# A change to a kernel

A Trainium2 kernel in Tile for eight cores. Each change is traced through the code before it is run; then its result is given, and at the end why.

## The inputs

From the reference program:

~~~python
D_MODEL = 1024
BATCH = 1
SEQ = 256
DEPTH = 1
MEM_LEN = 256
EPS = 1e-6
NEG_INF = -1e30
BIG = 1e30
GLA_HEADS = 4
GLA_DK = 64
GLA_DV = 128
GLA_RANK = 16
GLA_TAU = 16.0
GLA_CHUNK = 64
NSA_HEADS = 8
NSA_KV_GROUPS = 2
NSA_HPG = NSA_HEADS // NSA_KV_GROUPS
NSA_DH = 64
CMP_BLOCK = 32
CMP_STRIDE = 16
CMP_HIDDEN = 128
SLC_BLOCK = 64
SLC_TOPK = 16
WINDOW = 512
Q_BLOCK = 128
REL_BUCKETS = 32
REL_MAX_DIST = 2048
XA_HEADS = 4
XA_DH = D_MODEL // XA_HEADS
PEER_HEADS = 8
PEER_NKEYS = 128
PEER_EXPERTS = PEER_NKEYS * PEER_NKEYS
PEER_TOPK = 16
PEER_DKEY = 128
PEER_TOKEN_CHUNK = 128
IN_SIZES = (GLA_HEADS * GLA_DK, GLA_HEADS * GLA_DK, GLA_HEADS * GLA_DV, GLA_HEADS * GLA_DV, GLA_RANK,
            NSA_HEADS * NSA_DH,
            NSA_KV_GROUPS * NSA_DH, NSA_KV_GROUPS * NSA_DH,
            NSA_KV_GROUPS * NSA_DH, NSA_KV_GROUPS * NSA_DH,
            NSA_KV_GROUPS * NSA_DH, NSA_KV_GROUPS * NSA_DH,
            NSA_HEADS * 3)
IN_COLS = sum(IN_SIZES)
~~~

## The kernel

This version passes the check below. Parts that the changes do not touch are left out, as marked.

~~~python
import math
import numpy as np
import concourse.bass as bass
from concourse import mybir
F32 = mybir.dt.float32
F16 = mybir.dt.float16
BF16 = mybir.dt.bfloat16
U8 = mybir.dt.uint8
U32 = mybir.dt.uint32
ALU = mybir.AluOpType
ACT = mybir.ActivationFunctionType
AX = mybir.AxisListType
GROUPS = [list(range(8))]
# ... lines 14 to 27 left out
def _constants():
# ... lines 29 to 46 left out
    oh = np.zeros((33, 512), np.float32)
# ... lines 48 to 50 left out
    oh = oh.astype(ml_dtypes.bfloat16)
# ... lines 52 to 57 left out
def kernel(tc, ins, outs, debug=None):
# ... lines 59 to 63 left out
    t_oh = nc.inline_tensor(c_oh, name="k_oh")
    rdram = nc.dram_tensor("r_bounce", [1, 512], BF16)
    pid = nc.sync.partition_id()
    gpid = nc.gpsimd.partition_id()
    dma = nc.sync.dma_start
    gdma = nc.gpsimd.dma_start
# ... lines 70 to 78 left out
    ):
        def ps(dt=F32):
            n = 512 if dt == F32 else 1024
            return psp.tile([128, n], dt, name="bank", tag="bank")
        def dump(name, ap, shape):
            if debug is not None:
# ... lines 85 to 87 left out
        def evac(out_ap, in_ap):
            _flip[0] ^= 1
            if _flip[0]:
                nc.vector.tensor_copy(out=out_ap, in_=in_ap)
            else:
                nc.scalar.copy(out=out_ap, in_=in_ap)
# ... lines 94 to 118 stand in the diff
        idb = ka[:, 256:512].bitcast(BF16)
        jb = ka[:, 512:768].bitcast(BF16)
# ... lines 121 to 123 left out
        any31 = k32[:, 144:145]
        iota = kb[:, 0:256].bitcast(BF16)
        selm = kb[:, 256:384].bitcast(BF16)
        maskt = kb[:, 384:640]
        eps = cst.tile([128, 1], F32, name="eps")
        nc.vector.memset(eps[:], 1e-6)
        w_in = ins["w_in"][0].rearrange("(k p) c -> p k c", p=128)
        wt = sh.tile([128, 8, 464], BF16, name="wt", offset=0)
        wn = sh.tile([128, 8, 323], BF16, name="wn", offset=9472)
        hd64 = (pid // 2) * 64
        own = pid % 2
        gp = pid // 4
# ... lines 136 to 138 left out
        def seg(dst, off):
            dma(out=dst, in_=w_in[:, :, bass.ds(off, dst.shape[2])])
        def seg2(dst, src, i):
            for s_ in range(src.shape[2]):
                dma(out=dst[:, :, s_, :], in_=src[:, :, s_, bass.ds(i, 1), :].squeeze(2))
        two = lambda a: a.rearrange("p k (s c) -> p k s c", s=2)
        seg2(two(wt[:, :, 0:128]), wqk, pid // 2)
        dma(out=wt[:, :, 320:336], in_=w_in[:, :, 1536:1552])
        seg(wt[:, :, 128:192], pid * 64 + 1552)
        seg2(two(wt[:, :, 192:320]), wkv6[:, :, 2:5:2], gp)
        seg2(two(wt[:, :, 336:464]), wkv6[:, :, 0:2], gp)
        wnv = wn[:, :, 0:128].rearrange("p k (s c) -> p k s c", s=2)
        seg2(wnv, wvr, pid)
        seg2(two(wn[:, :, 192:320]), wkv6[:, :, 3:6:2], gp)
        seg(wn[:, :, 128:192], hd64 * 2 + (1 - own) * 64 + 512)
        seg(wn[:, :, 320:323], pid * 3 + 2832)
        ghd64 = (gpid // 2) * 64
        gown = gpid % 2
        gw2 = cst.tile([16, 64], BF16, name="gw2")
# ... lines 158 to 196 stand in the diff
            for t in range(2):
                gdma(out=xq[32 * j + 16 * t:32 * j + 16 * t + 16, :],
                     in_=xown[bass.ds(gpid, 1), t, :, 256 * j:256 * j + 256])
        gf = cst.tile([128, 256], BF16, name="gf")
# ... lines 201 to 220 stand in the diff
        def load_up(prior):
            for b in range(4):
                d = dma(out=ups[b // 2][:, 4 * (b % 2):4 * (b % 2) + 4], in_=upr[:, 4 * b:4 * b + 4])
                after(d, prior)
        iotax = cst.tile([128, 128, 8], BF16, name="iotax")
        nc.gpsimd.tensor_copy(out=iotax[:], in_=iota.unsqueeze(2).to_broadcast([128, 128, 8]))
        iotak = cst.tile([128, 16, 16], BF16, name="iotak")
        nc.gpsimd.tensor_copy(out=iotak[:], in_=iota16.unsqueeze(2).to_broadcast([128, 16, 16]))
        def rstd_from(ms, out_ap, scale=1.0):
            l = tmp.tile([128, 2], F32, name="lnt")
# ... lines 231 to 241 stand in the diff
            for t in range(2):
                nc.vector.tensor_scalar(out=hn[:, t], in0=src[:, t, :], scalar1=rs[:, t:t + 1], scalar2=None, op0=ALU.mult)
            for kk in range(2):
                p = ps(F16)
                for k in range(4):
                    for t in range(2):
                        c = 4 * kk + k
                        blk = hn[:, t, c:1024:8] if interleaved else hn[:, t, c * 128:c * 128 + 128]
                        nc.tensor.transpose(p[:, k * 256 + t * 128:k * 256 + t * 128 + 128], blk, id16)
# ... lines 251 to 263 stand in the diff
                nc.tensor.matmul(p[0:c1 - c0, 0:256], lhsT=wt[:, k, c0:c1], rhs=hnT[:, k, :], start=(k == 0), stop=(k == 7))
            return p
        p = projT(256, 336)
# ... lines 267 to 269 left out
        nc.scalar.copy(out=kwT[:], in_=p[0:64, 0:256])
        p = projT(0, 128)
# ... lines 272 to 308 stand in the diff
        nc.vector.tensor_copy(out=gbf[:], in_=gb[:])
        az = tmp.tile([64, 256], F32, name="az", bufs=1)
        nc.scalar.activation(az[:], p[0:64, 0:256], ACT.Abs, bias=gbf[:])
        zz = wk.tile([64, 256], F32, name="zz", tag="zz")
        nc.vector.tensor_scalar(out=zz[:], in0=p[0:64, 0:256], scalar1=gbf[:], scalar2=0.0, op0=ALU.add, op1=ALU.min)
        nc.scalar.activation(az[:], az[:], ACT.Exp, scale=-1.0)
        nc.scalar.activation(az[:], az[:], ACT.Ln, bias=1.0)
        nc.vector.tensor_tensor(out=zz[:], in0=zz[:], in1=az[:], op=ALU.subtract)
        bT = wk.tile([64, 256], F32, name="bT", tag="bT")
# ... lines 318 to 323 stand in the diff
        fr = tmp.tile([64, 3, 256], F32, name="fr", bufs=1)
        for n, L in enumerate(HALF):
# ... lines 326 to 331 stand in the diff
        for t in range(2):
            nk = 128 * (t + 1)
            qs = nqT[:, 128 * t:128 * t + 128]
            pS = ps()
            for n, (kT, _, _) in enumerate(kinds):
                o = pS[:, 256 * n:256 * n + nk]
                nc.tensor.matmul(o, lhsT=jb, rhs=hank[:, 128 - 128 * t:256], start=(n == 0), stop=False, skip_group_check=True)
                nc.tensor.matmul(o, lhsT=qs, rhs=kT[:, 0:nk], start=False, stop=True, skip_group_check=True)
            nm = tmp.tile([128, 2], F32, name="nm")
            nc.vector.tensor_reduce(out=nm[:], in_=pS[:].rearrange("p (a b) -> p a b", a=2)[:, :, 0:nk], axis=AX.X, op=ALU.max, negate=True)
# ... lines 342 to 346 left out
        def centred(eng, out, blk, refpos):
            bv = bT[:].rearrange("p (n b) -> p n b", b=blk)
            eng.tensor_tensor(out=out.rearrange("p (n b) -> p n b", b=blk), in0=bv,
                              in1=bv[:, :, refpos:refpos + 1].to_broadcast([64, 256 // blk, blk]), op=ALU.subtract)
        dd = tmp.tile([64, 256], F32, name="dd", bufs=1)
        ed = tmp.tile([64, 2, 256], F32, name="ed", bufs=1)
        centred(nc.gpsimd, dd[:], 32, 16)
        for n, L in enumerate(HALF):
            nb = 128 // L
            hv = lambda a_: a_.rearrange("p (b h l) -> p b h l", h=2, l=L)
            bv, dv = hv(bT[:]), hv(d3[:, n])
            ref = bv[:, :, 0, L - 1:L].to_broadcast([64, nb, L])
# ... lines 359 to 367 stand in the diff
        nc.tensor.matmul(p[:, 0:128], lhsT=fr[:, 0, 0:128], rhs=fr[:, 0, 128:256], start=True, stop=True)
        nc.scalar.copy(out=at[:, 2, :], in_=p[:, 0:128])
        p = ps()
        zrow = cst.tile([1, 256], F16, name="zrow")
        nc.gpsimd.memset(zrow[:], 0.0)
        nc.tensor.matmul(p[:, 0:256], lhsT=zrow[:, 0:128], rhs=zrow[:], start=True, stop=False, skip_group_check=True)
        def block(s0, t0, L, lhs, rhs, tile):
            o = 128 * tile
            nc.tensor.matmul(p[s0:s0 + L, o + t0:o + t0 + L], lhsT=lhs[:, o + s0:o + s0 + L], rhs=rhs[:, o + t0:o + t0 + L],
                             start=False, stop=True, skip_group_check=True)
# ... lines 378 to 387 left out
        for t in range(2):
            pe = pes[t]
            pT = ps(F16)
            for n in range(2):
                for kt in range(t + 1):
                    nc.tensor.transpose(pT[:, (2 * n + kt) * 128:(2 * n + kt) * 128 + 128], pe[:, n, 128 * kt:128 * kt + 128], id16)
            pts = tmp.tile([128, 2, 2, 128], F16, name="pts")
            nc.vector.tensor_copy(out=pts[:, :, 0:t + 1, :], in_=pT[:, 0:512].rearrange("p (a b c) -> p a b c", a=2, b=2)[:, :, 0:t + 1, :])
            ptss.append(pts)
# ... lines 397 to 404 stand in the diff
        for t in range(2):
            p = ps()
            pairs = ((0, 0),) if t == 0 else ((2, 0), (1, 1))
            for n, (a, tk) in enumerate(pairs):
                nc.tensor.matmul(p[:, 0:192], lhsT=at[:, a, :], rhs=v16[:, tk, 0:192], start=(n == 0), stop=(n == len(pairs) - 1))
            ss = tmp.tile([128, 1], F32, name="gss")
            jk = tmp.tile([128, 128], F32, name="gjk", bufs=1)
            nc.scalar.activation(jk[:].rearrange("p (a b) -> p a b", a=2), p[:, 0:256].rearrange("p (a b) -> p a b", a=2)[:, :, 0:64], ACT.Square, accum_out=ss[:])
            rs = tmp.tile([128, 1], F32, name="grs")
            rstd_from(ss[:], rs[:], 1.0 / 128)
            nc.vector.scalar_tensor_tensor(out=o_sb[:, t, 0:64], in0=p[:, 0:64], scalar=rs[:], in1=silu[:, t, :], op0=ALU.mult, op1=ALU.mult)
# ... lines 416 to 422 stand in the diff
        xx = tmp.tile([128, 2, 15], F32, name="cxx")
        nc.vector.tensor_tensor(out=xx[:], in0=ca[:, :, 0:15], in1=ca[:, :, 15:16].to_broadcast([128, 2, 15]), op=ALU.add)
        u = tmp.tile([128, 2, 15], F32, name="cu")
        nc.vector.tensor_tensor(out=u[:], in0=xx[:], in1=xx[:], op=ALU.mult)
# ... lines 427 to 434 stand in the diff
        nc.tensor.matmul(p[0:64, 0:15], lhsT=cw2[:, 0, :], rhs=cg[:, 0], start=True, stop=True)
        kcT = wk.tile([64, 15], F16, name="kcT")
        nc.vector.tensor_copy(out=kcT[:], in_=p[0:64, 0:15])
        p = ps()
        nc.tensor.matmul(p[0:15, 0:64], lhsT=cg[:, 1], rhs=cw2[:, 1, :], start=True, stop=True)
        vcm = wk.tile([15, 64], F16, name="vcm")
        nc.scalar.copy(out=vcm[:], in_=p[0:15, 0:64])
        pC = ps()
# ... lines 443 to 453 left out
        nc.vector.reciprocal(out=gl[:], in_=lall[:])
        nc.vector.tensor_tensor(out=gl[:], in0=gl[:], in1=gates[:], op=ALU.mult)
        pT = ps(F16)
# ... lines 457 to 459 left out
        nc.scalar.copy(out=ptc[:], in_=pT[0:15, 0:256])
        for t in range(2):
            pts = ptss[t]
            pO = ps()
            for n, (_, vo, _) in enumerate(kinds):
                for kt in range(t + 1):
                    nc.tensor.matmul(pO[:, 64 * n:64 * n + 64], lhsT=pts[:, n, kt, :], rhs=v16[:, kt, vo:vo + 64],
                                     start=(n == 0 and kt == 0), stop=(kt == t), skip_group_check=True)
            nc.tensor.matmul(pO[:, 128:192], lhsT=ptc[:, 128 * t:128 * t + 128], rhs=vcm[:], start=False, stop=True, skip_group_check=True)
            acc = tmp.tile([128, 64], F32, name="nacc")
# ... lines 470 to 491 stand in the diff
            with tc.collective(replica_groups=GROUPS, shared_outs=[dst], sems=1) as cc:
                inc = cc.remote_dma_broadcast_einops(dst, src, remote_sem=cc.sems[0], rearrange=pat)
                cc.wait_inc(cc.sems[0], inc, acquire=[dst])
        _dn = [0]
        def down_evac(i, o, p):
            if i >= 4:
                evac(o, p)
            else:
# ... lines 500 to 507 stand in the diff
                    for k in range(8):
# ... lines 509 to 517 stand in the diff
        for h in range(8):
# ... lines 519 to 538 stand in the diff
                for j in range(4):
                    nc.tensor.matmul(p[32 * j:32 * j + 32, 0:256], lhsT=lhs_of(k), rhs=w[:, k, 256 * j:256 * j + 256],
                                     start=(k == 0), stop=(k == 7))
            return p
        def local_rstd(h, nm):
            ss = tmp.tile([128, 1], F32, name="lss")
            jk = tmp.tile([128, 256], F32, name="ljk", bufs=1)
            nc.scalar.activation(jk[:], h[:], ACT.Square, accum_out=ss[:])
# ... lines 547 to 553 stand in the diff
            for q in range(2):
                nc.tensor.transpose(p[:, 128 * q:128 * q + 128], src[:, 128 * q:128 * q + 128], id16)
            pv = p[:, 0:256].rearrange("p (q j t) -> p q j t", q=2, j=4)
            if gi is None:
                nc.vector.tensor_copy(out=dst[:], in_=p[:, 0:256].rearrange("p (q c) -> p q c", q=2))
            else:
# ... lines 560 to 572 stand in the diff
        nc.vector.tensor_scalar(out=q16[:], in0=p[:, 0:256], scalar1=rs[:], scalar2=1.0 / 16.0, op0=ALU.mult, op1=ALU.mult)
        qT = wk.tile([128, 2, 128], F16, name="qT", tag="ksT")
        transpose_local(q16, qT)
        pS = ps()
        for q in range(2):
            for h in range(4):
                nc.tensor.matmul(pS[32 * h:32 * h + 32, 0:256], lhsT=qT[:, q, 32 * h:32 * h + 32], rhs=kvall[:, 2 * h + q, 0:256],
                                 start=(q == 0), stop=(q == 1))
        nm = tmp.tile([128, 1], F32, name="xnm")
        nc.vector.tensor_reduce(out=nm[:], in_=pS[:, 0:256], axis=AX.X, op=ALU.max, negate=True)
# ... lines 583 to 585 left out
        nc.vector.reciprocal(out=l[:], in_=l[:])
        pn = wk.tile([128, 256], F16, name="xpn", tag="xpn")
        nc.vector.tensor_scalar(out=pn[:], in0=pe[:], scalar1=l[:], scalar2=None, op0=ALU.mult)
        pnT = wk.tile([128, 2, 128], F16, name="xpnT", tag="xpnT")
        transpose_local(pn, pnT)
        pA = ps()
        for cidx in range(8):
            h = cidx // 2
            for mc in range(2):
                nc.tensor.matmul(pA[:, 32 * cidx:32 * cidx + 32], lhsT=kvall[:, cidx, 256 + 128 * mc:384 + 128 * mc],
                                 rhs=pnT[:, mc, 32 * h:32 * h + 32], start=(cidx == 0 and mc == 0), stop=(mc == 1), skip_group_check=True)
        xoT = wk.tile([128, 8, 32], F16, name="xoT")
# ... lines 598 to 609 stand in the diff
            i = h2[32 * j:32 * j + 32, :]
            r = rs[32 * j:32 * j + 32, :]
            if j % 2:
                nc.scalar.mul(o, i, r)
            else:
                nc.vector.tensor_scalar(out=o, in0=i, scalar1=r, scalar2=None, op0=ALU.mult)
        hall = sh.tile([32, 8, 1024], F16, name="hall", offset=0)
        allgather(hall[:], hsend[:], "R p c -> S p R c")
# ... lines 618 to 624 stand in the diff
        scores = []
        for q in range(2):
            p = ps()
# ... lines 628 to 630 left out
            nc.scalar.copy(out=s[:], in_=p[:, 0:256].rearrange("p (a b) -> p a b", a=2))
            scores.append(s)
        hT = sh.tile([128, 8, 256], F16, name="hT", offset=49152)
        for k in range(8):
# ... lines 635 to 643 stand in the diff
                for k in range(8):
# ... lines 645 to 650 stand in the diff
            v = tmp.tile([128, 2, 16], F32, name="sv")
            ix = tmp.tile([128, 2, 16], U32, name="six")
# ... lines 653 to 680 left out
            nc.vector.tensor_tensor(out=eq[:], in0=iotak[:].unsqueeze(1).to_broadcast([128, 2, 16, 16]),
                                    in1=abf[:].unsqueeze(2).to_broadcast([128, 2, 16, 16]), op=ALU.is_equal)
            eng.tensor_tensor(out=eq[:], in0=eq[:], in1=ixf[:].unsqueeze(3).to_broadcast([128, 2, 16, 16]), op=ALU.mult)
# ... lines 684 to 690 stand in the diff
        nc.vector.tensor_tensor(out=ent[:, 2], in0=ge[:], in1=gl[:].unsqueeze(2).to_broadcast([128, 2, 16]), op=ALU.mult)
        entT = wk.tile([128, 3, 32], F32, name="entT")
# ... lines 693 to 696 left out
        for t in range(2):
            gsend = sh.tile([128, 8, 16, 16], BF16, name="gsend%d" % t, offset=16384 + 4096 * t)
            for half in range(2):
                c = 2 * t + half
                ohs = stg.tile([128, 2, 1024], BF16, name="dst")
# ... lines 702 to 709 left out
                else:
                    nc.vector.tensor_tensor(out=ov[:, 0], in0=ov[:, 0], in1=per_t(2), op=ALU.mult)
                for b in range(2):
                    p = ps()
                    for tt in range(4):
                        nc.tensor.matmul(p[:, 128 * tt:128 * tt + 128], lhsT=ov[:, 1, :, 4 * b + tt], rhs=ov[:, 0, :, 4 * b + tt],
                                         start=(tt == 0), stop=(tt == 3), skip_group_check=True)
                    o = gsend[:].rearrange("p c i t -> p (c i) t")[:, :, 8 * half + 4 * b:8 * half + 4 * b + 4]
                    nc.scalar.copy(out=o, in_=p[:].rearrange("p (t i) -> p i t", t=4))
            gr = sh.tile([128, 8, 16, 16], BF16, name="grecv%d" % t, offset=24576 + 4096 * t)
# ... lines 720 to 726 stand in the diff
                sl = slice(2 * ib, 2 * ib + 2)
                nc.vector.tensor_tensor(out=act[:, sl, t],
                                        in0=gel[:, sl, :].rearrange("p a (r t c) -> p a r t c", r=8, t=2)[:, :, :, t, :],
                                        in1=grecv[t][:].rearrange("p r i c -> p i r c")[:, sl], op=ALU.mult)
            py = [ps() for _ in range(2)]
            for i in range(16):
                for hf in range(2):
                    nc.tensor.matmul(py[hf][:], lhsT=act[:, i, t].rearrange("p r c -> p (r c)"), rhs=ups[i // 8][:, i % 8, 512 * hf:512 * hf + 512],
                                     start=(i == 0), stop=(i == 15))
            ysend = sh.tile([128, 1024], BF16, name="ysend%d" % t, offset=53248 + 2048 * t)
            nc.vector.tensor_copy(out=ysend[:, 0:512], in_=py[0][:])
            nc.scalar.copy(out=ysend[:, 512:1024], in_=py[1][:])
# ... lines 739 to 749 stand in the diff
        h3g = wk.tile([128, 256], F32, name="h3g", tag="bT")
        nc.vector.tensor_tensor(out=h3g[:], in0=h3[:], in1=gf[:], op=ALU.mult)
        osend = wk.tile([32, 1024], BF16, name="osend", tag="hsend")
        for j in range(4):
            sl = slice(32 * j, 32 * j + 32)
            o = osend[:, 256 * j:256 * j + 256]
            if j == 3:
                nc.scalar.mul(o, h3g[sl, :], rs[sl, :])
# ... lines 758 to 764 left out
~~~

## The check

Each version is built for the chip and then run in the instruction-level simulator with its race detector on. The run must end, and the outputs must be finite and agree with the reference within bounds. A version can fail by a data race, a semaphore race, a deadlock, NaN or inf, wrong values, a read of memory that it has not written, or a refusal by the build. The simulator fills memory that was never written with NaN and refuses most reads of bytes that still belong to an earlier tile. Tile gives a tile its slot at its first write; tiles of one tag take their slots in the order in which the code first writes them, while other ready work may be reordered; a deadlock over slots is found when the kernel is built.

## Change 1, to the kernel above

~~~diff
--- before.py
+++ after.py
@@ -94,25 +94,29 @@
         def after(inst, prior):
             tc.add_manual_dep(inst.ins, prior.ins.name,
                               mybir.DependencyInfo(mybir.DependencyClass.Sync, mybir.DependencyReason.DATA), reason="load order")
+        def follow(inst, prior):
+            tc.add_manual_dep(inst.ins, prior.ins.name,
+                              mybir.DependencyInfo(mybir.DependencyClass.NoSync, mybir.DependencyReason.DATA), reason="engine order")
         ka = cst.tile([128, 256 + 512 + 580], U8, name="ka")
         kb = cst.tile([128, 384 + 256], U8, name="kb")
         oh = cst.tile([33, 512], BF16, name="oh")
-        grow = cst.tile([24, 128], BF16, name="grow")
+        grow = cst.tile([16, 128], BF16, name="grow")
         x_sb = sh.tile([128, 2, 1024], BF16, name="x_sb", offset=26944)
         xr = ins["x"][0].rearrange("(t p) d -> p t d", p=128)
-        gains = ("norm_mix", "norm_xattn", "norm_ffn")
+        gains = ("norm_xattn", "norm_ffn")
         def gain_row(q, n):
             q(out=grow[8 * n:8 * n + 8, :], in_=ins[gains[n]][0].rearrange("(k p) -> k p", p=128))
         dma(out=x_sb[:, 0, :], in_=xr[:, 0, :])
         nc.scalar.dma_start(out=x_sb[:, 1, :], in_=xr[:, 1, :])
+        g0row = cst.tile([8, 128], BF16, name="g0row")
+        nc.scalar.dma_start(out=g0row[:], in_=ins["norm_mix"][0].rearrange("(k p) -> k p", p=128))
         nc.scalar.dma_start(out=ka[:], in_=t_a[:, :])
+        nc.scalar.dma_start(out=oh[:], in_=t_oh[:, :])
         relc = cst.tile([33, 1], BF16, name="relc")
         nc.vector.memset(relc[:], -1e30)
         gdma(out=relc[0:32, :], in_=ins["rel_bias"][:, bass.ds(gpid, 1)])
         gain_row(gdma, 0)
-        gdma(out=oh[:], in_=t_oh[:, :])
         gain_row(gdma, 1)
-        gain_row(gdma, 2)
         gmem = cst.tile([128, 8], BF16, name="gmem")
         gdma(out=gmem[:], in_=ins["norm_mem"][0].rearrange("(p k) -> p k", k=8))
         id16 = ka[:, 0:256].bitcast(F16)
@@ -158,39 +162,15 @@
         gdma(out=gw2[:], in_=ins["gla_gate_w2"][0][:, bass.ds(ghd64, 64)])
         gb = cst.tile([64, 1], BF16, name="gb")
         gdma(out=gb[:], in_=ins["gla_gate_b"][0][bass.ds(ghd64, 64)].unsqueeze(1))
-        prow = cst.tile([32, 128], BF16, name="prow")
-        gdma(out=prow[0:16, :], in_=ins["cmp_pos_k"][0].rearrange("(m l) d -> m (l d)", l=2))
-        gdma(out=prow[16:32, :], in_=ins["cmp_pos_v"][0].rearrange("(m l) d -> m (l d)", l=2))
+        prow = cst.tile([16, 256], BF16, name="prow")
+        gdma(out=prow[0:8, :], in_=ins["cmp_pos_k"][0].rearrange("(m l) d -> m (l d)", l=4))
+        gdma(out=prow[8:16, :], in_=ins["cmp_pos_v"][0].rearrange("(m l) d -> m (l d)", l=4))
         gon = cst.tile([128, 64], BF16, name="gon")
         gdma(out=gon[:], in_=ins["gla_out_norm"][0][bass.ds(gown * 64, 64)].partition_broadcast(128))
         gdma(out=kb[:], in_=t_b[:, :])
         cw2 = cst.tile([128, 2, 64], BF16, name="cw2")
         for n, nm in enumerate(("k", "v")):
             gdma(out=cw2[:, n], in_=ins[f"cmp_{nm}_w2"][0])
-        pg = ps(BF16)
-        nc.tensor.transpose(pg[:, 0:24], grow[:], idb[0:24, 0:24])
-        nc.tensor.transpose(pg[:, 32:64], prow[:], idb[0:32, 0:32])
-        gT = cst.tile([128, 4, 8], F32, name="gT")
-        nc.vector.tensor_copy(out=gT[:, 0:3], in_=pg[:, 0:24].rearrange("p (a b) -> p a b", a=3))
-        nc.gpsimd.tensor_copy(out=gT[:, 3], in_=gmem[:])
-        posT = cst.tile([128, 2, 16], F16, name="posT")
-        nc.vector.tensor_copy(out=posT[:], in_=pg[:, 32:64].rearrange("p (a b) -> p a b", a=2))
-        pr = ps()
-        nc.tensor.matmul(pr[0:1, :], lhsT=relc[:], rhs=oh[:], start=True, stop=True)
-        rrow = cst.tile([1, 512], BF16, name="rrow")
-        nc.vector.tensor_copy(out=rrow[:], in_=pr[0:1, :])
-        dma(out=rdram[:, :], in_=rrow[:])
-        mem_sb = sh.tile([128, 2, 1024], BF16, name="mem_sb", offset=31040)
-        dma(out=mem_sb[:], in_=ins["mem"][0].rearrange("(t p) d -> p t d", p=128))
-        wkv = sh.tile([128, 2, 8, 128], BF16, name="wkv", offset=22848)
-        dma(out=wkv[:, 0], in_=ins["xa_wk"][0].rearrange("(p k) c -> p k c", k=8))
-        dma(out=wkv[:, 1], in_=ins["xa_wv"][0].rearrange("(p k) c -> p k c", k=8))
-        hank = cst.tile([128, 384], BF16, name="hank")
-        hsrc = bass.AP(tensor=rdram[:, :].tensor, offset=0, ap=[[1, 128], [1, 384]])
-        dma(out=hank[:], in_=hsrc)
-        cw1 = sh.tile([128, 2, 16, 128], BF16, name="cw1", offset=14656)
-        for n, nm in enumerate(("k", "v")):
-            dma(out=cw1[:, n], in_=ins[f"cmp_{nm}_w1"][0].rearrange("(m p) h -> p m h", p=128))
         xq = wk.tile([128, 256], BF16, name="xq")
         xown = ins["x"][0].rearrange("(t r p) d -> r t p d", t=2, p=16)
         for j in range(4):
@@ -201,20 +181,15 @@
         for j in range(4):
             gdma(out=gf[32 * j:32 * j + 32, :], in_=ins["norm_final"][256 * j:256 * j + 256].partition_broadcast(32))
         skn = wk.tile([128, 16, 64], BF16, name="skn")
-        dma(out=skn[:], in_=ins["peer_subkeys"][0].rearrange("h f k d -> k (h f) d"))
         dn = ins["peer_down"][0].rearrange("(i p) d -> p i d", p=128)
         dstage = {}
         def down_load(b):
             dst = stg.tile([128, 2, 1024], BF16, name="dst")
-            dma(out=dst[:], in_=dn[:, 2 * b:2 * b + 2])
             dstage[b] = dst
-        for b in range(4):
-            down_load(b)
-        wout = wts.tile([128, 8, 1024], BF16, name="wout", offset=0)
-        for h in range(2):
-            dma(out=wout[64 * h:64 * h + 64], in_=ins["w_out"][0][512 * h:512 * h + 512].rearrange("(r p) c -> p r c", p=64))
+            return dma(out=dst[:], in_=dn[:, 2 * b:2 * b + 2])
+        wo2 = wts.tile([128, 1024], BF16, name="wo2", offset=0)
         xwq = wts.tile([128, 8, 1024], BF16, name="xwq", offset=16384)
-        dma(out=xwq[:], in_=ins["xa_wq"][0].rearrange("(k p) c -> p k c", p=128))
+        xwqr = ins["xa_wq"][0].rearrange("(k p) c -> p k c", p=128)
         downT = wts.tile([128, 8, 16, 128], BF16, name="downT", offset=32768)
         ups = [wts.tile([128, 8, 1024], BF16, name="up%d" % n, offset=16384 * n) for n in range(2)]
         upr = ins["peer_up"][0].rearrange("(i p) d -> p i d", p=128)
@@ -231,11 +206,13 @@
             n = ms.shape[1]
             nc.scalar.activation(l[:, 0:n], ms, ACT.Ln, bias=eps[:], scale=scale)
             nc.scalar.activation(out_ap, l[:, 0:n], ACT.Exp, scale=-0.5)
-        def norm_T(src, gi, dst, interleaved=False):
+        def norm_T(src, gi, dst, interleaved=False, behind=None):
             ss = tmp.tile([128, 2], F32, name="ss2")
             junk = sh.tile([128, 1024], F32, name="junk", offset=49248)
             for t in range(2):
-                nc.scalar.activation(junk[:], src[:, t, :], ACT.Square, accum_out=ss[:, t:t + 1])
+                sq = nc.scalar.activation(junk[:], src[:, t, :], ACT.Square, accum_out=ss[:, t:t + 1])
+                if behind is not None:
+                    follow(sq, behind)
             rs = tmp.tile([128, 2], F32, name="rs2")
             rstd_from(ss[:], rs[:], 1.0 / 1024)
             hn = sh.tile([128, 2, 1024], F16, name="hn", offset=53344)
@@ -251,13 +228,50 @@
                 for k in range(4):
                     o = dst[:, 4 * kk + k, :]
                     i = p[:, k * 256:k * 256 + 256]
-                    g = gT[:, gi, 4 * kk + k:4 * kk + k + 1]
+                    g = gi[:, 4 * kk + k:4 * kk + k + 1]
                     if k % 2:
                         nc.scalar.mul(o, i, g)
                     else:
                         nc.vector.tensor_scalar(out=o, in0=i, scalar1=g, scalar2=None, op0=ALU.mult)
+        g0T = cst.tile([128, 8], F32, name="g0T")
+        gT = cst.tile([128, 3, 8], F32, name="gT")
+        pg = ps(BF16)
+        nc.tensor.transpose(pg[:, 0:8], g0row[:], idb[0:8, 0:8])
+        nc.vector.tensor_copy(out=g0T[:], in_=pg[:, 0:8])
         hnT = sh.tile([128, 8, 256], F16, name="hnT", offset=35136)
-        norm_T(x_sb, 0, hnT)
+        norm_T(x_sb, g0T, hnT)
+        pr = ps()
+        nc.tensor.matmul(pr[0:1, :], lhsT=relc[:], rhs=oh[:], start=True, stop=True)
+        rrow = cst.tile([1, 512], BF16, name="rrow")
+        nc.scalar.copy(out=rrow[:], in_=pr[0:1, :])
+        dma(out=rdram[:, :], in_=rrow[:])
+        hank = cst.tile([128, 384], BF16, name="hank")
+        hsrc = bass.AP(tensor=rdram[:, :].tensor, offset=0, ap=[[1, 128], [1, 384]])
+        dma(out=hank[:], in_=hsrc)
+        cw1 = sh.tile([128, 2, 8, 2, 128], BF16, name="cw1", offset=14656)
+        for n, nm in enumerate(("k", "v")):
+            dma(out=cw1[:, n], in_=ins[f"cmp_{nm}_w1"][0].rearrange("(m p t) h -> p m t h", p=128, t=2))
+        mem_sb = sh.tile([128, 2, 1024], BF16, name="mem_sb", offset=31040)
+        dma(out=mem_sb[:], in_=ins["mem"][0].rearrange("(t p) d -> p t d", p=128))
+        wkv = sh.tile([128, 2, 8, 128], BF16, name="wkv", offset=22848)
+        dma(out=wkv[:, 0], in_=ins["xa_wk"][0].rearrange("(p k) c -> p k c", k=8))
+        dma(out=wkv[:, 1], in_=ins["xa_wv"][0].rearrange("(p k) c -> p k c", k=8))
+        dma(out=skn[:], in_=ins["peer_subkeys"][0].rearrange("h f k d -> k (h f) d"))
+        for h in range(2):
+            dma(out=wo2[64 * h:64 * h + 64, :], in_=ins["w_out"][0][bass.ds(pid * 64 + 512 * h, 64), :])
+        for b in range(2):
+            down_load(b)
+        dma(out=xwq[:, 0:4], in_=xwqr[:, 0:4])
+        def late_constants():
+            pg = ps(BF16)
+            nc.tensor.transpose(pg[:, 0:16], grow[:], idb[0:16, 0:16])
+            for two in range(2):
+                nc.tensor.transpose(pg[:, 32 + 16 * two:48 + 16 * two], prow[:, two:256:2], idb[0:16, 0:16])
+            nc.vector.tensor_copy(out=gT[:, 0:2], in_=pg[:, 0:16].rearrange("p (a b) -> p a b", a=2))
+            nc.gpsimd.tensor_copy(out=gT[:, 2], in_=gmem[:])
+            posT = cst.tile([128, 2, 2, 8], F16, name="posT")
+            nc.vector.tensor_copy(out=posT[:], in_=pg[:, 32:64].rearrange("p (a b c) -> p a b c", a=2, b=2))
+            return posT
         def projT(c0, c1):
             p = ps()
             for k in range(8):
@@ -272,37 +286,6 @@
         qk = sh.tile([64, 2, 256], F32, name="qk", offset=47200)
         nc.scalar.mul(qk[:, 0, :], p[0:64, 0:256], 0.125)
         nc.vector.tensor_copy(out=qk[:, 1, :], in_=p[64:128, 0:256])
-        p = projT(128, 256)
-        nqT = wk.tile([64, 256], F16, name="nqT", tag="nqT")
-        nc.scalar.mul(nqT[:], p[0:64, 0:256], 0.125)
-        ksT = wk.tile([64, 256], F16, name="ksT", tag="ksT")
-        nc.vector.tensor_copy(out=ksT[:], in_=p[64:128, 0:256])
-        win = wk.tile([128, 2, 16, 16], F16, name="win")
-        p = projT(336, 464)
-        for n in range(2):
-            nc.gpsimd.tensor_copy(out=win[:, n, :, 15:16], in_=posT[:, n, :].unsqueeze(2))
-            src = p[64 * n:64 * n + 64, 0:256].rearrange("p (n m l) -> p l m n", n=16, m=8, l=2)
-            for half in range(2):
-                for mh in range(2):
-                    o = win[64 * half:64 * half + 64, n, 8 * mh:8 * mh + 8, 0:15]
-                    if half:
-                        nc.vector.tensor_copy(out=o, in_=src[:, half, :, mh:mh + 15])
-                    else:
-                        nc.scalar.copy(out=o, in_=src[:, half, :, mh:mh + 15])
-        zn = sh.tile([128, 2, 323], F32, name="zn", offset=43328)
-        v16 = sh.tile([128, 2, 320], F16, name="v16", offset=45920)
-        for t in range(2):
-            p = ps()
-            for k in range(8):
-                nc.tensor.matmul(p[:, 0:323], lhsT=hnT[:, k, 128 * t:128 * t + 128], rhs=wn[:, k, :], start=(k == 0), stop=(k == 7))
-            nc.scalar.copy(out=zn[:, t, :], in_=p[:, 0:323])
-            nc.vector.tensor_copy(out=v16[:, t, :], in_=p[:, 0:320])
-        gates = wk.tile([128, 2, 3], F32, name="gates")
-        nc.scalar.activation(gates[:], zn[:, :, 320:323], ACT.Exp, scale=-1.0)
-        nc.vector.tensor_scalar(out=gates[:], in0=gates[:], scalar1=1.0, scalar2=None, op0=ALU.add)
-        nc.vector.reciprocal(out=gates[:], in_=gates[:])
-        nc.vector.tensor_tensor(out=gates[:, 0, 0:1], in0=gates[:, 0, 0:1], in1=any31, op=ALU.mult)
-        o_sb = wk.tile([128, 2, 128], F16, name="o_sb")
         p = ps()
         nc.tensor.matmul(p[0:64, 0:256], lhsT=gw2[:], rhs=glrT[:], start=True, stop=True)
         gbf = cst.tile([64, 1], F32, name="gbf")
@@ -318,6 +301,11 @@
         ones = cst.tile([64, 256], F32, name="ones")
         nc.gpsimd.memset(ones[:], 1.0)
         nc.vector.tensor_tensor_scan(out=bT[:], data0=ones[:], data1=zz[:], initial=0.0, op0=ALU.mult, op1=ALU.add)
+        p = projT(128, 256)
+        nqT = wk.tile([64, 256], F16, name="nqT", tag="nqT")
+        nc.scalar.mul(nqT[:], p[0:64, 0:256], 0.125)
+        ksT = wk.tile([64, 256], F16, name="ksT", tag="ksT")
+        nc.vector.tensor_copy(out=ksT[:], in_=p[64:128, 0:256])
         at = wk.tile([128, 3, 128], F16, name="at")
         nc.gpsimd.memset(at[:], 0.0)
         HALF = (128, 64, 32)
@@ -326,6 +314,37 @@
             hv = lambda a: a.rearrange("p (b h l) -> p b h l", h=2, l=L)
             for h in range(2):
                 nc.gpsimd.tensor_copy(out=hv(fr[:, n])[:, :, h], in_=hv(qk[:, 1 - h])[:, :, h])
+        posT = late_constants()
+        win = wk.tile([128, 2, 8, 2, 16], F16, name="win")
+        p = ps()
+        for k in range(8):
+            for two in range(2):
+                nc.tensor.matmul(p[64 * two:64 * two + 64, 0:256], lhsT=wt[:, k, 336 + two:464:2], rhs=hnT[:, k, :],
+                                 start=(k == 0), stop=(k == 7))
+        for n in range(2):
+            for two in range(2):
+                nc.gpsimd.tensor_copy(out=win[:, n, :, two, 15:16], in_=posT[:, two, n, :].unsqueeze(2))
+                for g in range(4):
+                    base = p[64 * two + 32 * n:64 * two + 32 * n + 32, g:g + 1]
+                    src = bass.AP(tensor=base.tensor, offset=base.offset, ap=[list(base.ap[0]), [4, 8], [16, 15]])
+                    o = win[32 * g:32 * g + 32, n, :, two, 0:15]
+                    if g % 2:
+                        nc.vector.tensor_copy(out=o, in_=src)
+                    else:
+                        nc.scalar.copy(out=o, in_=src)
+        zn = sh.tile([128, 2, 323], F32, name="zn", offset=43328)
+        v16 = sh.tile([128, 2, 320], F16, name="v16", offset=45920)
+        for t in range(2):
+            p = ps()
+            for k in range(8):
+                nc.tensor.matmul(p[:, 0:323], lhsT=hnT[:, k, 128 * t:128 * t + 128], rhs=wn[:, k, :], start=(k == 0), stop=(k == 7))
+            nc.scalar.copy(out=zn[:, t, :], in_=p[:, 0:323])
+            nc.vector.tensor_copy(out=v16[:, t, :], in_=p[:, 0:320])
+        gates = wk.tile([128, 2, 3], F32, name="gates")
+        nc.scalar.activation(gates[:], zn[:, :, 320:323], ACT.Exp, scale=-1.0)
+        nc.gpsimd.tensor_scalar(out=gates[:], in0=gates[:], scalar1=1.0, scalar2=-1.0, op0=ALU.add, op1=ALU.pow)
+        nc.vector.tensor_tensor(out=gates[:, 0, 0:1], in0=gates[:, 0, 0:1], in1=any31, op=ALU.mult)
+        o_sb = wk.tile([128, 2, 128], F16, name="o_sb")
         kinds = ((kwT, 256, 2), (ksT, 192, 1))
         lall = wk.tile([128, 2, 3], F32, name="lall")
         pes = []
@@ -359,9 +378,9 @@
             nc.vector.tensor_tensor(out=dv[:, :, 0], in0=ref, in1=bv[:, :, 0], op=ALU.subtract)
             nc.vector.tensor_tensor(out=dv[:, :, 1], in0=bv[:, :, 1], in1=ref, op=ALU.subtract)
         nc.scalar.activation(d3[:], d3[:], ACT.Exp, scale=1.0 / 16.0)
-        nc.gpsimd.tensor_scalar(out=ed[:, 0], in0=dd[:], scalar1=1280.0, scalar2=None, op0=ALU.min)
-        nc.gpsimd.tensor_scalar(out=ed[:, 1], in0=dd[:], scalar1=-1.0, scalar2=1280.0, op0=ALU.mult, op1=ALU.min)
-        nc.scalar.activation(ed[:], ed[:], ACT.Exp, scale=1.0 / 16.0)
+        nc.vector.tensor_scalar(out=ed[:, 0], in0=dd[:], scalar1=1280.0, scalar2=None, op0=ALU.min)
+        nc.vector.tensor_scalar(out=ed[:, 1], in0=dd[:], scalar1=-1.0, scalar2=1280.0, op0=ALU.mult, op1=ALU.min)
+        edx = nc.scalar.activation(ed[:], ed[:], ACT.Exp, scale=1.0 / 16.0)
         nc.vector.tensor_tensor(out=fr[:], in0=fr[:], in1=d3[:], op=ALU.mult)
         nc.vector.tensor_tensor(out=ed[:], in0=ed[:], in1=qk[:], op=ALU.mult)
         p = ps()
@@ -397,8 +416,7 @@
         silu = wk.tile([128, 2, 64], F32, name="silu")
         grz = zn[:, :, 64:128]
         nc.scalar.activation(silu[:], grz, ACT.Exp, scale=-1.0)
-        nc.gpsimd.tensor_scalar(out=silu[:], in0=silu[:], scalar1=1.0, scalar2=None, op0=ALU.add)
-        nc.vector.reciprocal(out=silu[:], in_=silu[:])
+        nc.gpsimd.tensor_scalar(out=silu[:], in0=silu[:], scalar1=1.0, scalar2=-1.0, op0=ALU.add, op1=ALU.pow)
         nc.gpsimd.tensor_tensor(out=silu[:], in0=silu[:], in1=grz, op=ALU.mult)
         for t in range(2):
             nc.gpsimd.tensor_tensor(out=silu[:, t, :], in0=silu[:, t, :], in1=gon[:], op=ALU.mult)
@@ -416,7 +434,7 @@
         p = ps()
         for n in range(2):
             for m in range(16):
-                nc.tensor.matmul(p[:, 16 * n:16 * n + 16], lhsT=cw1[:, n, m, :], rhs=win[:, n, m, :],
+                nc.tensor.matmul(p[:, 16 * n:16 * n + 16], lhsT=cw1[:, n, m // 2, m % 2, :], rhs=win[:, n, m // 2, m % 2, :],
                                  start=(n == 0 and m == 0), stop=(m == 15), skip_group_check=True)
         ca = tmp.tile([128, 2, 16], F32, name="ca")
         nc.vector.tensor_copy(out=ca[:], in_=p[:, 0:32].rearrange("p (a b) -> p a b", a=2))
@@ -427,8 +445,7 @@
         nc.vector.tensor_scalar(out=u[:], in0=u[:], scalar1=0.044715, scalar2=1.0, op0=ALU.mult, op1=ALU.add)
         nc.vector.tensor_tensor(out=u[:], in0=u[:], in1=xx[:], op=ALU.mult)
         nc.scalar.activation(u[:], u[:], ACT.Exp, scale=-2.0 * math.sqrt(2.0 / math.pi))
-        nc.vector.tensor_scalar(out=u[:], in0=u[:], scalar1=1.0, scalar2=None, op0=ALU.add)
-        nc.vector.reciprocal(out=u[:], in_=u[:])
+        nc.gpsimd.tensor_scalar(out=u[:], in0=u[:], scalar1=1.0, scalar2=-1.0, op0=ALU.add, op1=ALU.pow)
         cg = tmp.tile([128, 2, 15], F16, name="cg")
         nc.vector.tensor_tensor(out=cg[:], in0=u[:], in1=xx[:], op=ALU.mult)
         p = ps()
@@ -470,22 +487,24 @@
             nc.vector.tensor_scalar(out=acc[:], in0=pO[:, 0:64], scalar1=gl[:, t, 2:3], scalar2=None, op0=ALU.mult)
             nc.vector.scalar_tensor_tensor(out=acc[:], in0=pO[:, 64:128], scalar=gl[:, t, 1:2], in1=acc[:], op0=ALU.mult, op1=ALU.add)
             nc.vector.scalar_tensor_tensor(out=o_sb[:, t, 64:128], in0=pO[:, 128:192], scalar=gl[:, t, 0:1], in1=acc[:], op0=ALU.mult, op1=ALU.add)
-        memT = sh.tile([128, 8, 256], F16, name="memT", offset=39232)
-        norm_T(mem_sb, 3, memT, interleaved=True)
-        kvs = wk.tile([128, 512], F16, name="kvs")
-        p = ps()
-        for k in range(8):
-            nc.tensor.matmul(p[:, 0:256], lhsT=wkv[:, 0, k, :], rhs=memT[:, k, :], start=(k == 0), stop=(k == 7))
-        evac(kvs[:, 0:256], p[:, 0:256])
-        p = ps()
-        for t in range(2):
-            for k in range(8):
-                nc.tensor.matmul(p[:, 128 * t:128 * t + 128], lhsT=memT[:, k, 128 * t:128 * t + 128], rhs=wkv[:, 1, k, :],
-                                 start=(t == 0 and k == 0), stop=(k == 7), skip_group_check=True)
-        evac(kvs[:, 256:512], p[:, 0:256])
+        pT = ps(F16)
+        for t in range(2):
+            nc.tensor.transpose(pT[:, 128 * t:128 * t + 128], o_sb[:, t, :], id16)
+        oT = wk.tile([128, 256], F16, name="oT")
+        nc.vector.tensor_copy(out=oT[:], in_=pT[:, 0:256])
+        psend = wts.tile([128, 2, 1024], F16, name="psend", offset=2048)
+        for t in range(2):
+            for hf in range(2):
+                p = ps()
+                nc.tensor.matmul(p[:], lhsT=oT[:, 128 * t:128 * t + 128], rhs=wo2[:, 512 * hf:512 * hf + 512], start=True, stop=True)
+                o = psend[:, t, 512 * hf:512 * hf + 512]
+                if hf:
+                    ps_copy = nc.scalar.copy(out=o, in_=p[:])
+                else:
+                    nc.vector.tensor_copy(out=o, in_=p[:])
         kvall = wk.tile([128, 8, 512], F16, name="kvall")
-        def allgather(dst, src, pat):
-            with tc.collective(replica_groups=GROUPS, shared_outs=[dst], sems=1) as cc:
+        def allgather(dst, src, pat, **kw):
+            with tc.collective(replica_groups=GROUPS, shared_outs=[dst], sems=1, **kw) as cc:
                 inc = cc.remote_dma_broadcast_einops(dst, src, remote_sem=cc.sems[0], repeat=pat)
                 cc.wait_inc(cc.sems[0], inc, acquire=[dst])
         def alltoall(dst, src, pat):
@@ -500,8 +519,6 @@
                 nc.scalar.copy(out=o, in_=p)
         def down_tiles(count):
             for b in range(_dn[0], _dn[0] + count):
-                if b not in dstage:
-                    down_load(b)
                 dst = dstage[b]
                 for ii in range(2):
                     p = ps(BF16)
@@ -509,9 +526,25 @@
                         nc.tensor.transpose(p[:, 128 * k:128 * k + 128], dst[:, ii, 128 * k:128 * k + 128], idb)
                     down_evac(2 * b + ii, downT[:, :, 2 * b + ii, :], p[:].rearrange("p (k e) -> p k e", k=8))
             _dn[0] += count
+        prec = wts.tile([128, 2, 1024], F16, name="prec", offset=6144)
+        alltoall(prec[:], psend[:], "R (S p) t c -> S (R p) t c")
+        xwq_dma = dma(out=xwq[:, 4:8], in_=xwqr[:, 4:8])
+        after(xwq_dma, ps_copy)
+        memT = sh.tile([128, 8, 256], F16, name="memT", offset=39232)
+        norm_T(mem_sb, gT[:, 2, :], memT, interleaved=True, behind=edx)
+        kvs = wk.tile([128, 512], F16, name="kvs")
+        p = ps()
+        for k in range(8):
+            nc.tensor.matmul(p[:, 0:256], lhsT=wkv[:, 0, k, :], rhs=memT[:, k, :], start=(k == 0), stop=(k == 7))
+        evac(kvs[:, 0:256], p[:, 0:256])
+        p = ps()
+        for t in range(2):
+            for k in range(8):
+                nc.tensor.matmul(p[:, 128 * t:128 * t + 128], lhsT=memT[:, k, 128 * t:128 * t + 128], rhs=wkv[:, 1, k, :],
+                                 start=(t == 0 and k == 0), stop=(k == 7), skip_group_check=True)
+        evac(kvs[:, 256:512], p[:, 0:256])
+        allgather(kvall[:], kvs[:], "R p f -> S p R f", stream="kv")
         down_tiles(2)
-        oall = sh.tile([16, 8, 2, 128], F16, name="oall", offset=35136)
-        alltoall(oall[:], o_sb[:], "R (S p) t c -> S p R t c")
         bd = wk.tile([128, 8, 256], BF16, name="bd")
         nc.gpsimd.memset(bd[:], 0.0)
         p = ps(BF16)
@@ -519,20 +552,10 @@
             nc.tensor.transpose(p[:, 128 * h:128 * h + 128], skn[:, 2 * h:2 * h + 2, :].rearrange("p a b -> p (a b)"), idb)
         nc.vector.tensor_copy(out=bd[0:64, :, 0:128], in_=p[0:64, :].rearrange("p (h k) -> p h k", h=8))
         nc.vector.tensor_copy(out=bd[64:128, :, 128:256], in_=p[64:128, :].rearrange("p (h k) -> p h k", h=8))
-        down_tiles(6)
         xwo = sh.tile([128, 8, 1024], BF16, name="xwo", offset=0)
         xwo_dma = dma(out=xwo[:], in_=ins["xa_wo"][0].rearrange("(k p) c -> p k c", p=128))
         pwq = sh.tile([128, 8, 1024], BF16, name="pwq", offset=16384)
         pwq_dma = dma(out=pwq[:], in_=ins["peer_wq"][0].rearrange("(k p) c -> p k c", p=128))
-        allgather(kvall[:], kvs[:], "R p f -> S p R f")
-        pO = ps(F16)
-        for r in range(8):
-            for t in range(2):
-                nc.tensor.transpose(pO[:, 32 * r + 16 * t:32 * r + 16 * t + 16], oall[:, r, t, :], id16[0:16, 0:16])
-        oT = wk.tile([128, 8, 32], F16, name="oT")
-        oT_copy = nc.vector.tensor_copy(out=oT[:], in_=pO[:, 0:256].rearrange("p (r t) -> p r t", r=8))
-        after(xwo_dma, oT_copy)
-        after(pwq_dma, oT_copy)
         def col_proj(lhs_of, w):
             p = ps()
             for k in range(8):
@@ -547,7 +570,8 @@
             p = ps()
             nc.tensor.matmul(p[:, 0:1], lhsT=bm, rhs=ss[:], start=True, stop=True)
             rs = tmp.tile([128, 1], F32, name="lrs")
-            rstd_from(p[:, 0:1], rs[:])
+            nc.vector.tensor_scalar(out=rs[:], in0=p[:, 0:1], scalar1=1e-6, scalar2=None, op0=ALU.add)
+            nc.gpsimd.tensor_scalar(out=rs[:], in0=rs[:], scalar1=-0.5, scalar2=None, op0=ALU.pow)
             return rs
         def transpose_local(src, dst, gi=None):
             p = ps(F16)
@@ -560,13 +584,22 @@
                 for q in range(2):
                     g = gT[:, gi, :].rearrange("p (j q) -> p q j", q=2)[:, q, :].unsqueeze(2).to_broadcast([128, 4, 32])
                     nc.vector.tensor_tensor(out=dst[:, q, :].rearrange("p (j t) -> p j t", j=4), in0=pv[:, q], in1=g, op=ALU.mult)
-        p = col_proj(lambda k: oT[:, k, :], wout)
+        def select_sum(parts):
+            p = ps()
+            for t in range(2):
+                for j in range(4):
+                    nc.tensor.matmul(p[32 * j:32 * j + 32, 0:256], lhsT=selm[:, 32 * t:32 * t + 32],
+                                     rhs=parts[t][:, 256 * j:256 * j + 256], start=(t == 0), stop=(t == 1))
+            return p
+        p = select_sum([prec[:, 0, :], prec[:, 1, :]])
         h1f = wk.tile([128, 256], F16, name="h1f", tag="glrT")
-        nc.vector.tensor_tensor(out=h1f[:], in0=p[:, 0:256], in1=xq[:], op=ALU.add)
+        h1f_op = nc.vector.tensor_tensor(out=h1f[:], in0=p[:, 0:256], in1=xq[:], op=ALU.add)
+        after(xwo_dma, h1f_op)
+        after(pwq_dma, h1f_op)
         h1 = wk.tile([128, 256], F32, name="h1")
         nc.vector.tensor_tensor(out=h1[:], in0=p[:, 0:256], in1=xq[:], op=ALU.add)
         hn2T = wk.tile([128, 2, 128], F16, name="hn2T", tag="kwT")
-        transpose_local(h1f, hn2T, 1)
+        transpose_local(h1f, hn2T, 0)
         rs = local_rstd(h1f, "a")
         p = col_proj(lambda k: hn2T[:, k % 2, 32 * (k // 2):32 * (k // 2) + 32], xwq)
         q16 = wk.tile([128, 256], F16, name="q16", tag="nqT")
@@ -598,12 +631,14 @@
         nc.vector.tensor_copy(out=xoT[:], in_=pA[:, 0:256].rearrange("p (r t) -> p r t", r=8))
         p = col_proj(lambda k: xoT[:, k, :], xwo)
         h2f = wk.tile([128, 256], F16, name="h2f", tag="xpn")
-        nc.vector.tensor_tensor(out=h2f[:], in0=p[:, 0:256], in1=h1[:], op=ALU.add)
+        h2f_op = nc.vector.tensor_tensor(out=h2f[:], in0=p[:, 0:256], in1=h1[:], op=ALU.add)
+        for b in range(2, 4):
+            after(down_load(b), h2f_op)
         h2 = wk.tile([128, 256], F32, name="h2")
         nc.vector.tensor_tensor(out=h2[:], in0=p[:, 0:256], in1=h1[:], op=ALU.add)
         rs = local_rstd(h2f, "b")
         hn3T = wk.tile([128, 2, 128], F16, name="hn3T", tag="xpnT")
-        transpose_local(h2f, hn3T, 2)
+        transpose_local(h2f, hn3T, 1)
         hsend = wk.tile([32, 1024], F16, name="hsend", tag="hsend")
         for j in range(4):
             o = hsend[:, 256 * j:256 * j + 256]
@@ -618,7 +653,6 @@
         p = col_proj(lambda k: hn3T[:, k % 2, 32 * (k // 2):32 * (k // 2) + 32], pwq)
         pq16 = wk.tile([128, 256], F16, name="pq16")
         pq_copy = nc.scalar.mul(pq16[:], p[:, 0:256], rs[:])
-        load_up(pq_copy)
         pqT = wk.tile([128, 2, 128], F16, name="pqT")
         transpose_local(pq16, pqT)
         ent = wk.tile([128, 3, 2, 16], F32, name="ent")
@@ -635,9 +669,15 @@
             p = ps(F16)
             for r in range(8):
                 nc.tensor.transpose(p[:, 32 * r:32 * r + 32], hall[:, r, 128 * k:128 * k + 128], id16[0:32, 0:32])
-            nc.scalar.mul(hT[:, k, :], p[:, 0:256], gT[:, 2, k:k + 1])
+            nc.scalar.mul(hT[:, k, :], p[:, 0:256], gT[:, 1, k:k + 1])
         gel = sh.tile([128, 16, 256], BF16, name="gel", offset=32768)
         for ib in range(8):
+            if ib >= 2:
+                down_tiles(1)
+                if ib + 2 < 8:
+                    down_load(ib + 2)
+                if ib + 2 == 7:
+                    load_up(pq_copy)
             p = ps()
             for ii in range(2):
                 i = 2 * ib + ii
@@ -645,6 +685,8 @@
                     nc.tensor.matmul(p[:, 256 * ii:256 * ii + 256], lhsT=downT[:, k, i, :], rhs=hT[:, k, :],
                                      start=(ii == 0 and k == 0), stop=(k == 7), skip_group_check=True)
             nc.scalar.activation(gel[:, 2 * ib:2 * ib + 2, :].rearrange("p a b -> p (a b)"), p[:], ACT.Gelu_apprx_tanh)
+        euler = cst.tile([128, 2, 16], F32, name="euler")
+        nc.gpsimd.memset(euler[:], math.e)
         tvs = wk.tile([128, 2, 16], F32, name="tvs")
         for q in range(2):
             s = scores[q]
@@ -684,7 +726,7 @@
             nc.vector.tensor_reduce(out=ent[:, 0:2, q, :], in_=eq[:].rearrange("p h a k -> p h k a"), axis=AX.X, op=ALU.add)
         ge = tmp.tile([128, 2, 16], F32, name="gex")
         nc.vector.tensor_tensor(out=ge[:], in0=tvs[:], in1=tvs[:, :, 0:1].to_broadcast([128, 2, 16]), op=ALU.subtract)
-        nc.scalar.activation(ge[:], ge[:], ACT.Exp)
+        nc.gpsimd.tensor_tensor(out=ge[:], in0=euler[:], in1=ge[:], op=ALU.pow)
         gl = tmp.tile([128, 2], F32, name="gsum")
         nc.vector.tensor_reduce(out=gl[:], in_=ge[:], axis=AX.X, op=ALU.add)
         nc.vector.reciprocal(out=gl[:], in_=gl[:])
@@ -720,7 +762,6 @@
             alltoall(gr[:], gsend[:], "R p S i t -> S p R i t")
             grecv.append(gr)
         act = sh.tile([128, 16, 2, 8, 16], BF16, name="act", offset=40960)
-        nc.scalar.preload_act_table_set("natural_log_exp_and_others")
         yrecv = []
         for t in range(2):
             for ib in range(8):
@@ -739,11 +780,7 @@
             yr = sh.tile([128, 1024], BF16, name="yrecv%d" % t, offset=16384 + 2048 * t)
             alltoall(yr[:], ysend[:], "R (S p) c -> S (R p) c")
             yrecv.append(yr)
-        p = ps()
-        for t in range(2):
-            for j in range(4):
-                nc.tensor.matmul(p[32 * j:32 * j + 32, 0:256], lhsT=selm[:, 32 * t:32 * t + 32],
-                                 rhs=yrecv[t][:, 256 * j:256 * j + 256], start=(t == 0), stop=(t == 1))
+        p = select_sum([y[:] for y in yrecv])
         h3 = wk.tile([128, 256], F32, name="h3", tag="zz")
         nc.vector.tensor_tensor(out=h3[:], in0=p[:, 0:256], in1=h2[:], op=ALU.add)
         rs = local_rstd(h3, "c")
~~~

### Trace

1. Hunks in order.
 - `follow` adds a NoSync edge. `grow` becomes 16 rows and `g0row` [8,128] is new. `oh` and `g0row` load on the scalar queue.
 - `prow` becomes [16,256]. The early constant block is taken out.
 - `down_load` returns its DMA. `wout` becomes `wo2` [128,1024], and `xwq` loads in halves.
 - `norm_T` takes a gain AP and `behind`. `g0T`, `gT` [128,3,8], `late_constants`, a new `cw1` layout and moved loads follow.
 - `nqT`/`ksT` move behind the scan; `win`, `zn` and `gates` move behind `fr`.
 - Pool `pow` replaces add-plus-reciprocal, the rstd and one Exp.
 - `oall` goes; `psend`, `prec` and `select_sum` come in. The kv gather moves and gets `stream="kv"`.
 - Down tiles spread into the `gel` loop, `load_up` moves, and the table preload goes.

2. Gain indices. `gain_row(gdma, 0)` and `gain_row(gdma, 1)` write `grow` rows 0-7 and 8-15, xattn and ffn. The transpose reads all 16. `gT[:, 0:2]` gets them and `gT[:, 2]` gets `gmem`. Readers: `transpose_local(h1f, hn2T, 0)` is xattn, `transpose_local(h2f, hn3T, 1)` and `gT[:, 1, k:k + 1]` are ffn, and `gT[:, 2, :]` goes to memory. `g0T` serves x. Nothing reads a stale index 3.

3. Is any `gT` read placed before its write? `late_constants()` is called before `win`; the first reader is `norm_T(mem_sb, ...)`, later. The name `two` was a lambda, and the main-level `for two in range(2)` overwrites it, but all `two(wt...)` calls stand earlier. Inside `late_constants` it is local.

4. Compression layout. `"(m p t) h -> p m t h"` with p=128, t=2 gives row 256m+2p+t. A row is 64l+d, so with p=32g+e: l=4m+g and d=2e+t. For `prow`, column 64(l%4)+d of block m equals 2p+t; `prow[:, two:256:2]` has 128 columns, and its transpose lands in `pg[:, 32+16*two:48+16*two]` with inner order (n, m). `posT[:, two, n, :]` agrees with `(a b c)`.

5. The projection for `win`: `wt[:, k, 336 + two:464:2]` has 64 columns for both values (336..462 and 337..463). Column i is n=i//32, d=2(i%32)+two. So partition 64·two+32n+e holds d=2e+two. `base` selects those 32 partitions at column g; the steps `[4, 8], [16, 15]` read token g+4m+16w. First is 0, a middle one (g=1, m=3, w=7) is 125, the last 3+28+224=255, inside 256. Output is `win[32 * g:..., n, m, two, w]`, token 16w+l with l=4m+g. This matches `cw1[:, n, m // 2, m % 2, :]`, since both use (m//2, m%2) as (block, two).

6. Is that hand-built PSUM pattern legal? Dim 0 is `base.ap[0]`, the row step, and the later steps stay within the row, as the Trainium skill's SBUF page requires for partitions. VectorE and ScalarE read it, both allowed. Starts are multiples of 32 with 32 partitions. Does tracking survive `bass.AP(tensor=base.tensor, ...)`? The handle is the same, and `hsrc` is built in that way too, though on a DRAM tensor. Builder behaviour beyond that is not printed.

7. Two interleaved accumulations in that bank: two=0 writes partitions 0-63, two=1 writes 64-127. The PSUM page scopes `first_mm` to bank × quadrants, so neither start clears the other. `posT` is copied to `win` column 15 by gpsimd from SBUF, so Pool does not touch PSUM.

8. Output projection. `o_sb[:, t, :]` is [128 tokens, 128 channels]; its transpose goes to `oT[:, 128t:...]`. `wo2` rows 0-63 are w_out rows 64·pid, rows 64-127 are 512+64·pid, which equals slice r=pid of the removed `wout`. Each core thus makes its partial product, one 512-column bank per matmul. All four 512-column pieces of `psend` are written.

9. Exchange: `"R (S p) t c -> S (R p) t c"`, p=16. Receiver S gets on partition 16R+p token 128t+16S+p from core R. `select_sum` is the old final code with `parts[t]`: `selm[:, 32t:32t+32]` sums over R and places 16t+p. Rows 32j+16t+p, columns 256j.. agree with `xq`. The j outputs lie in separate quadrants, so `start=(t == 0)` per j is sound. The mixed bf16 × fp16 operands feed only TensorE and land in fp32 PSUM.

10. Addresses in `wts`: `wo2` 0-2048, `psend` 2048-6144, `prec` 6144-10240, `xwq` 16384-32768, `downT` 32768-65536. No live overlap. `ups[0]` covers 0-16384 and `ups[1]` the xwq range; `load_up(pq_copy)` follows `pq_copy`, which depends through h2f and h1 on `prec` and `xwq` reads. The `psend` send is a tracked read in the collective. In `sh`: `cw1` 2·8·2·128·2=8192, so 14656-22848; `wkv` to 26944, x to 31040, mem to 35136, hnT to 39232, memT to 43328, `zn` 43328-45912. Disjoint.

11. `pwq` 16384-32768 covers `wkv` and part of `mem_sb`. `h1f_op` does not follow from the kv matmuls, so is the manual edge enough? It is labelled load order; the removed `oT_copy` edge equally did not imply those reads. The overwrite of readers emitted earlier rests on Tile's WAR tracking and tile releases, which the pool owns.

12. Can the queue lock? `xwo_dma` and `pwq_dma` wait for `h1f_op`. That needs `prec`, `xq`, `selm`; their loads, and the second `xwq` half, precede on their queues. `down_load(2)` and `(3)` wait for `h2f_op`, which needs `xwo`, issued earlier. No cycle.

13. Down loop: loads 0,1 early; `down_tiles(2)` uses them; 2,3 after h2f. ib=2: tile 2, load 4. ib=3: tile 3, load 5. ib=5: tile 5, load 7 and `load_up`. ib=7: tile 7. `downT` i=2ib, 2ib+1 is written before its matmul: ib=0,1 use tiles 0,1. `dstage` always has the key. Each load is emitted before its reader, and buffers retire in order. The pool's buffer count is left out.

14. `pow`: 1+exp(-z) raised to -1 equals the reciprocal; an infinite base gives 0. `rs` is (ms+1e-6)^-0.5, with PSUM read by VectorE first and Pool then on SBUF. `euler` is memset, then e^ge with ge ≤ 0. Operand order is in0^in1. Whether Pool takes `pow`, the Trainium skill does not say; nothing printed refuses it.

15. `follow(sq, behind)`: both on ScalarE, `edx` emitted earlier, so a NoSync order edge is consistent and forms no cycle. The scan's `zz` and `bT` read the gate bank before `p` is rebound.

16. `rrow` to `rdram` to `hank`: the DRAM read now directly follows the write. The DMA page says one queue does not order them; Tile must supply the wait through its tracking of `rdram`, on the same handle, for which instruction spacing is irrelevant.

17. The gather: `kvs` is fully written by two `evac` calls before it; `kvall` is read after. `stream="kv"` goes into `tc.collective`, whose code is not shown; all cores issue it in the same order, and each collective uses its own `cc.sems[0]`.

18. Weighing: layout, indices and buffer lifetimes all close. The remaining risks are the `stream` keyword, Pool `pow`, and the pattern on a PSUM tile. The riskiest new access is the strided `src` in `win`, closed by the 255 bound and the matching `cw1` order. The forecast is a pass.

Verdict before the run: it passes the check (chance of passing: 76 in 100).

### Result

The version was refused by the build.

~~~text
AssertionError: tensor_scalar on nc.gpsimd: op0=add and op1=pow must each be one of bypass, add, subtract, mult, max, min, is_equal, is_gt, is_ge, is_le, is_lt, the Pool engine's TENSOR_SCALAR op set (neuron-cc: NCC_IXCG966 "Instruction engine check failed (Pool)"; a bit-vector op pair is a Vector-engine-only form there, NCC_IBIR766). not_equal and the bit-vector ops run on nc.vector.tensor_scalar; divide, pow, mod and abs_max on neither engine's tensor_scalar
~~~

## Trying a fix

The message says that the build takes no `pow` in a Pool `tensor_scalar`. Its pair `op0=add`, `op1=pow` is the form that change 1 gave `gates`, and again `silu` and `u`; `local_rstd` has the same slip with `op0=ALU.pow`. Vector is no way out, since the message excludes `pow` from both engines' `tensor_scalar`. The repair must supply 1/(1+x) and ms^-0.5 with other instructions. For the three sums the Pool add stays and Vector's `reciprocal` follows, as the older code had it. For `local_rstd` the square root stays off ScalarE, as the change wants, by a Pool `tensor_tensor` with an exponent tile of -0.5. That is the form of the `euler` line, which the message does not reject, so that line stays.

~~~diff
--- before.py
+++ after.py
@@ -132,4 +132,6 @@
         eps = cst.tile([128, 1], F32, name="eps")
         nc.vector.memset(eps[:], 1e-6)
+        mhalf = cst.tile([128, 1], F32, name="mhalf")
+        nc.vector.memset(mhalf[:], -0.5)
         w_in = ins["w_in"][0].rearrange("(k p) c -> p k c", p=128)
         wt = sh.tile([128, 8, 464], BF16, name="wt", offset=0)
@@ -343,5 +345,6 @@
         gates = wk.tile([128, 2, 3], F32, name="gates")
         nc.scalar.activation(gates[:], zn[:, :, 320:323], ACT.Exp, scale=-1.0)
-        nc.gpsimd.tensor_scalar(out=gates[:], in0=gates[:], scalar1=1.0, scalar2=-1.0, op0=ALU.add, op1=ALU.pow)
+        nc.gpsimd.tensor_scalar(out=gates[:], in0=gates[:], scalar1=1.0, scalar2=None, op0=ALU.add)
+        nc.vector.reciprocal(out=gates[:], in_=gates[:])
         nc.vector.tensor_tensor(out=gates[:, 0, 0:1], in0=gates[:, 0, 0:1], in1=any31, op=ALU.mult)
         o_sb = wk.tile([128, 2, 128], F16, name="o_sb")
@@ -417,5 +420,6 @@
         grz = zn[:, :, 64:128]
         nc.scalar.activation(silu[:], grz, ACT.Exp, scale=-1.0)
-        nc.gpsimd.tensor_scalar(out=silu[:], in0=silu[:], scalar1=1.0, scalar2=-1.0, op0=ALU.add, op1=ALU.pow)
+        nc.gpsimd.tensor_scalar(out=silu[:], in0=silu[:], scalar1=1.0, scalar2=None, op0=ALU.add)
+        nc.vector.reciprocal(out=silu[:], in_=silu[:])
         nc.gpsimd.tensor_tensor(out=silu[:], in0=silu[:], in1=grz, op=ALU.mult)
         for t in range(2):
@@ -446,5 +450,6 @@
         nc.vector.tensor_tensor(out=u[:], in0=u[:], in1=xx[:], op=ALU.mult)
         nc.scalar.activation(u[:], u[:], ACT.Exp, scale=-2.0 * math.sqrt(2.0 / math.pi))
-        nc.gpsimd.tensor_scalar(out=u[:], in0=u[:], scalar1=1.0, scalar2=-1.0, op0=ALU.add, op1=ALU.pow)
+        nc.gpsimd.tensor_scalar(out=u[:], in0=u[:], scalar1=1.0, scalar2=None, op0=ALU.add)
+        nc.vector.reciprocal(out=u[:], in_=u[:])
         cg = tmp.tile([128, 2, 15], F16, name="cg")
         nc.vector.tensor_tensor(out=cg[:], in0=u[:], in1=xx[:], op=ALU.mult)
@@ -572,5 +577,5 @@
             rs = tmp.tile([128, 1], F32, name="lrs")
             nc.vector.tensor_scalar(out=rs[:], in0=p[:, 0:1], scalar1=1e-6, scalar2=None, op0=ALU.add)
-            nc.gpsimd.tensor_scalar(out=rs[:], in0=rs[:], scalar1=-0.5, scalar2=None, op0=ALU.pow)
+            nc.gpsimd.tensor_tensor(out=rs[:], in0=rs[:], in1=mhalf[:], op=ALU.pow)
             return rs
         def transpose_local(src, dst, gi=None):
~~~

No printed `tensor_scalar` keeps `pow`, and add is in the Pool set that the message lists. The main risk is that Pool's `tensor_tensor` refuses `pow` as well, which would hit both `local_rstd` and `euler`. The tile `mhalf` adds 4 bytes per partition, padded to 32, in a pool whose total is not printed. The build stopped early, so a later fault, such as in `stream="kv"` or the strided `win` source, could still be hidden. A pass is somewhat more likely than not. Chance of passing: 64 in 100.

The patched version passed the check.

The run confirms that Pool takes the plain add in `tensor_scalar` and `pow` in `tensor_tensor`, for `rs` and for `euler`; the patched version was not run on a chip. The patch cures the fault and gives up the fused add-and-power of `gates`, `silu` and `u`. One phrase is wrong: "the Pool add stays", "as the older code had it", is true of `silu` only, since `gates` and `u` had `nc.vector.tensor_scalar`.

## Why change 1 failed

The deciding rule comes from the build's message: which ALU ops are allowed depends on the engine and on the instruction form, here `tensor_scalar`. No schedule enters into it. Before the change, the printed Pool `tensor_scalar` calls used `ALU.add`, `ALU.min` and `ALU.mult`, the reciprocals were `nc.vector.reciprocal`, and `rs` came from `rstd_from`, which runs on ScalarE.

On a chip. The build refuses this version, so no program exists and nothing reaches a chip.

The trace in hindsight. Step 14 is where it went wrong. It checked the algebra of `pow`, then wrote "nothing printed refuses it" and let the absence of a rule stand as permission. It also treated `tensor_scalar` and `tensor_tensor` as one question, though the two forms are separate instructions. The printed code gave a warning: none of its Pool `tensor_scalar` calls before the change used `pow`, and four new ones did. That is a hint, not proof; the proof needs the builder's op list.

"An infinite base gives 0" in the same step had no source either. Step 9 closed the mixed bf16 × fp16 matmul merely by saying that it feeds TensorE; the patched version keeps that matmul and passes. Step 18 did rank "Pool `pow`" among the risks, yet forecast a pass. The other two risks that it named, the `stream` keyword and the pattern on a PSUM tile, are unchanged in the patched version, and the check accepted them. Step 15 has a slip without effect: it says that `zz` and `bT` read the gate bank, but its printed readers are `az` and `zz`; the scan that writes `bT` reads `ones` and `zz`.

To carry over. When a change moves arithmetic to another engine or fuses it into one instruction, check each ALU op against the list for that engine and that instruction form: on Pool, `pow` was refused in `tensor_scalar` and accepted in `tensor_tensor`.
